# A change to a kernel

A Trainium2 kernel in raw Bass. Each change is traced through the code before it is run; then its result is given, and at the end why.

## The inputs

From the reference program:

~~~python
D_MODEL = 1024
BATCH = 1
SEQ = 2048
DEPTH = 1
DEC_BATCH = 8
DEC_SEQ = 4
PAST_LEN = 8192
PAGE_SIZE = 128
PLE_DIM = 256
EPS = 1e-6
A_HEADS = 4
A_DQK = 128
A_DV = 256
A_QK = A_HEADS * A_DQK
A_WIDTH = A_HEADS * A_DV
CONV_W = 4
CHUNK = 64
FORGET_BIAS = 3.0
B_HEADS = 8
B_KV = 2
B_HD = 128
B_WIDTH = B_HEADS * B_HD
IDX_HEADS = 8
IDX_DIM = 64
TOPK_MAX = 256
Q_BLOCK = 128
IN_SPLITS = (
    ('a_q', A_QK), ('a_k', A_QK), ('a_v', A_WIDTH), ('a_i', A_HEADS), ('a_f', A_HEADS),
    ('a_o', A_WIDTH), ('a_z', A_WIDTH),
    ('b_q', B_WIDTH), ('b_k', B_KV * B_HD), ('b_v', B_KV * B_HD), ('b_iq', IDX_HEADS * IDX_DIM),
    ('b_ik', IDX_DIM), ('b_iw', IDX_HEADS), ('b_z', B_WIDTH),
    ('g_a', D_MODEL), ('g_b', D_MODEL),
)
IN_COLS = sum(n for _, n in IN_SPLITS)
kernel_name = 'hybrid_mlstm_dsa_parallel_decode_step'
~~~

The reference program's inputs, by name, type and shape:

~~~text
x_prompt: float32 [1, 2048, 1024]
x_sample: float32 [8, 4, 1024]
cache_k: float32 [1, 640, 128, 2, 128]
cache_v: float32 [1, 640, 128, 2, 128]
cache_idx_k: float32 [1, 640, 128, 64]
page_table: int32 [8, 64]
state_C: float32 [1, 8, 4, 256, 128]
state_n: float32 [1, 8, 4, 128]
state_m: float32 [1, 8, 4]
state_conv: float32 [1, 8, 3, 1024]
p_prompt: float32 [1, 1, 2048, 256]
p_sample: float32 [1, 8, 4, 256]
w_in: float32 [1, 1024, 9296]
conv_w: float32 [1, 4, 1024]
conv_b: float32 [1, 1024]
if_bias: float32 [1, 8]
norm_a: float32 [1, 1024]
w_a_proj: float32 [1, 1024, 1024]
w_b_proj: float32 [1, 1024, 1024]
w_out: float32 [1, 1024, 1024]
norm_pre: float32 [1, 1024]
norm_post: float32 [1, 1024]
w_ple: float32 [1, 256, 1024]
w_ple_gate: float32 [1, 1024, 1024]
~~~

## The kernel

This version passes the check below. Parts that the changes do not touch are left out, as marked.

~~~python
import math
from contextlib import ExitStack
import concourse.bass as bass
from concourse import mybir
F32 = mybir.dt.float32
BF16 = mybir.dt.bfloat16
I32 = mybir.dt.int32
U32 = mybir.dt.uint32
ALU = mybir.AluOpType
ACT = mybir.ActivationFunctionType
AX_X = mybir.AxisListType.X
P = 128
D = 1024
KT = D // P
SEQ = 2048
NB = SEQ // P
DB, DT = 8, 4
SR = DB * DT
ROWS = SEQ + SR
NT = NB + 1
G = 5
GW = ROWS // G
# ... lines 23 to 31 left out
PLE = 256
# ... lines 33 to 39 left out
CH = 512
ROW_CHUNKS = [C_BK, C_AV, C_AV + CH]
ROW_UNITS = NT * len(ROW_CHUNKS)
TURN_PAIRS = [C_AO + 256 * n for n in range(4)] + [C_AZ + 256 * n for n in range(4)] + \
    [C_BZ + 256 * n for n in range(4)] + [C_GA + 256 * n for n in range(8)]
R_AV, R_BKV = 0, 2 * CH
# ... lines 46 to 66 left out
def load_norm_operands(sp, c, d, done):
    xt, gcol, sconv = norm_operands(c)
    for n in range(2):
        sp.dma_start(xt[n], prompt_tile(d, n)).then_inc(done, 16)
    sp.dma_start(gcol, d["norm_pre"].rearrange("a (t p) -> (a p) t", p=P)).then_inc(done, 16)
    sp.dma_start(sconv, d["state_conv"].rearrange("a b j c -> (a b j) c")).then_inc(done, 16)
def norm_phase(nc, c, d):
    with ExitStack() as ctx:
        sb = lambda name, shape, dt=F32: ctx.enter_context(nc.sbuf_tensor(name, shape, dt))
        sem = phase_semaphores(nc, ctx, "norm")
        xt, gcol, sconv = norm_operands(c)
        xs = [sb(f"xs{p}", [P, D]) for p in range(2)]
        junk = sb("junk", [P, D])
        ss = sb("ss", [P, 2])
        rt = sb("rt", [P, 2])
        rstd = sb("rstd", [P, 2])
        xps = [ctx.enter_context(nc.psum_tensor(f"xps{p}", [P, 2, 4, P], F32)) for p in range(2)]
        cps = ctx.enter_context(nc.psum_tensor("cps", [P, KT, 24], F32))
        x_loaded = [sem(f"x_loaded{p}") for p in range(2)]
        weights_loaded = sem("weights_loaded")
        squared, rooted, rstd_ready, scaled = sem("squared"), sem("rooted"), sem("rstd_ready"), sem("scaled")
        transposed, evac_a, evac_v = sem("transposed"), sem("evac_a"), sem("evac_v")
        conv_t = sem("conv_t")
        halo = sem("halo")
        def pairs(eng, body):
            for p in range(2):
# ... lines 93 to 126 left out
        def _(act):
# ... lines 128 to 130 left out
                    act.wait_ge(x_loaded[p], 16 * j)
                    act.wait_ge(rstd_ready, n - 1)
                nc.scalar.activation(junk[0:rows, :], xt[p][0:rows, :], ACT.Square,
                                     accum_out=ss[0:rows, p:p + 1]).then_inc(squared, 1)
                act.wait_ge(squared, n + 1)
                nc.scalar.activation(rt[0:rows, p:p + 1], ss[0:rows, p:p + 1], ACT.Sqrt, scale=1.0 / D,
                                     bias=c["eps"][0:rows, 0:1]).then_inc(rooted, 1)
# ... lines 138 to 144 stand in the diff
        @block.vector
        def _(dve):
            dve.wait_ge(conv_t, 1)
            nc.vector.tensor_copy(c["us"][:, :, :, 0:3],
                                  cps[:, :, :].rearrange("p t (b j) -> p t b j", j=3)).then_inc(halo, 1)
            def scale(j, p, rows, warm):
                n = 2 * j + p
                dve.wait_ge(rooted, n + 1)
                if warm:
                    dve.wait_ge(scaled, n - 1)
                nc.vector.reciprocal(rstd[0:rows, p:p + 1], rt[0:rows, p:p + 1]).then_inc(rstd_ready, 1)
                dve.wait_ge(rstd_ready, n + 1)
                if warm:
                    dve.wait_ge(transposed, n - 1)
                nc.vector.tensor_scalar(xs[p][0:rows, :], xt[p][0:rows, :], rstd[0:rows, p:p + 1], None,
                                        ALU.mult).then_inc(scaled, 1)
# ... lines 161 to 169 stand in the diff
            for t in range(KT):
                ins = nc.tensor.transpose(cps[:, t, :], sconv[:, t * P:(t + 1) * P], c["ident"][0:24, 0:24])
            ins.then_inc(conv_t, 1)
            def tile(j, p, rows, warm):
# ... lines 174 to 181 stand in the diff
                ins.then_inc(transposed, 1)
            pairs(pe, tile)
def transposed_projection_phase(nc, c, d):
    with ExitStack() as ctx:
        sb = lambda name, shape, dt=F32: ctx.enter_context(nc.sbuf_tensor(name, shape, dt))
        sem = phase_semaphores(nc, ctx, "transposed_projection")
        wt = c["wt"]
        u = [sb(f"u{p}", [P, 3 + ROWS]) for p in range(2)]
        acc = [c["kT"][:, p, :] for p in range(2)]
        sig = sb("sig", [P, ROWS])
# ... lines 192 to 198 left out
        gi = sb("gi", [4, ROWS])
        ki = sb("ki", [P, ROWS])
# ... lines 201 to 207 left out
        ab, bt, gg = mt, gf[:, 0:SEQ], lf[:, 0:SEQ]
        pg = ctx.enter_context(nc.psum_tensor("pg", [P, G, 512], F32))
        pt = ctx.enter_context(nc.psum_tensor("pt", [P, 3, 512], F32))
# ... lines 211 to 242 left out
        def _(sp):
            def load(j, p, col):
                sp.wait_ge(group_mm, G * (2 * j + p - 1))
                sp.dma_start(wt[p][:, :, :], w_in[:, :, bass.ds(col, P)]).then_inc(w_loaded[p], 16)
# ... lines 247 to 267 left out
            sp.dma_start(d["sg"][1], gi[:, SEQ:ROWS]).then_inc(sample_stored, 16)
            loads(6, 7, C_BQ + 4 * P)
            sp.wait_ge(gate_step, 3 + NB + 1)
            sp.dma_start(d["o_m_prompt"][0, 0].rearrange("(h a) -> h a", a=1), mt[:, SEQ - 1:SEQ]).then_inc(gate_stored, 16)
# ... lines 272 to 297 left out
        def _(pool):
# ... lines 299 to 309 left out
            def store(j, p, conv, warm):
# ... lines 311 to 314 left out
                else:
                    pool.wait_ge(group_out, G * (n + 1))
                    src = u[p][:, 0:ROWS]
# ... lines 318 to 323 left out
        def _(pe):
            def groups(w, bank_free, m, done):
                for g in range(G):
                    bank_free(g)
                    for k in range(KT):
                        ins = nc.tensor.matmul(pg[0:m, g, 0:GW], w[:, k, 0:m], c["xnT"][:, k, g * GW:(g + 1) * GW],
# ... lines 330 to 355 left out
            for x, src in enumerate((mt, gg)):
                for h in range(4):
                    ins = nc.tensor.matmul(pb[:, x, h, :], sel[:, h, :], src[0:4, P - 1:SEQ:P], start=True, stop=True)
# ... lines 359 to 362 left out
            for n in range(NT):
# ... lines 364 to 371 left out
        def _(act):
            act.wait_ge(consts, 16 * 6)
            act.wait_ge(halo0, 2)
            def tile(j, p, conv, warm):
                n = 2 * j + p
                for g in range(G):
                    act.wait_ge(group_mm, G * n + g + 1)
                    if conv:
                        if g == 0 and warm:
                            act.wait_ge(conv_step, STEPS * (n - 1))
                        nc.scalar.copy(u[p][:, 3 + g * GW:3 + (g + 1) * GW], pg[:, g, 0:GW]).then_inc(group_out, 1)
                    else:
                        if g == 0:
                            act.wait_ge(stored[p], 16 * j)
                        nc.scalar.copy(u[p][:, g * GW:(g + 1) * GW], pg[:, g, 0:GW]).then_inc(group_out, 1)
# ... lines 387 to 393 left out
            for g in range(G):
                at = slice(g * GW, (g + 1) * GW)
                act.wait_ge(small_mm, g + 1)
                nc.scalar.copy(ki[0:SMALL_END, at], pg[0:SMALL_END, g, 0:GW]).then_inc(small_out, 1)
# ... lines 398 to 408 left out
            for h in range(2):
                nc.scalar.copy(rows35[:, h * 512:(h + 1) * 512], pt[0:35, h, :]).then_inc(raw_rows, 1)
# ... lines 411 to 416 left out
        def _(dve):
            dve.wait_ge(qs_set, 2)
            dve.wait_ge(consts, 16 * 6)
            def tile(j, p, conv, warm):
# ... lines 421 to 425 left out
                av = a[:, SEQ:ROWS].rearrange("p (b t) -> p b t", t=DT)
                nc.vector.tensor_copy(us[:, n, :, 3:7],
                                      raw[:, 3 + SEQ:3 + ROWS].rearrange("p (b t) -> p b t", t=DT)).then_inc(conv_step, 1)
                nc.vector.tensor_copy(last3[:, n, :], raw[:, SEQ:SEQ + 3]).then_inc(conv_step, 1)
                for k in range(4):
                    wk = cw[:, k, bass.ds(n, 1)]
                    dve.wait_ge(conv_step, STEPS * n + 2 * k + 2)
                    for o, i in ((a[:, 0:SEQ], raw[:, k:k + SEQ]), (av, us[:, n, :, k:k + DT])):
                        if k == 0:
                            ins = nc.vector.tensor_scalar(o, i, wk, cw[:, 4, bass.ds(n, 1)], ALU.mult, ALU.add)
# ... lines 436 to 439 left out
                nc.vector.scalar_tensor_tensor(a, a, qs[:, bass.ds(n, 1)], sig[:, :],
# ... lines 441 to 456 left out
            nc.vector.tensor_copy(lfs[:, :], lf[:, SEQ:ROWS]).then_inc(gate_step, 1)
            nc.vector.tensor_tensor_scan(mt[:, 0:SEQ], lf[:, 0:SEQ], gi[:, 0:SEQ], 0.0, ALU.add, ALU.max).then_inc(gate_step, 1)
# ... lines 459 to 462 left out
            nc.vector.tensor_tensor(gg, bt, mt[:, 0:SEQ], ALU.subtract).then_inc(gate_step, 1)
# ... lines 464 to 492 left out
RING = 4
def projection_events():
    events = [("row", n, m) for n in range(len(ROW_CHUNKS)) for m in range(NT)]
# ... lines 496 to 520 left out
def row_projection_and_topk_phase(nc, c, d):
    with ExitStack() as ctx:
# ... lines 523 to 526 left out
        score = [sb(f"score{p}", [P, SEQ]) for p in range(2)]
        mask = [sb(f"mask{p}", [P, SEQ], BF16) for p in range(2)]
# ... lines 529 to 546 left out
        st_av = kT_flat[:, 0:RING * CH].rearrange("p (n e) -> p n e", n=RING)
        pr = ctx.enter_context(nc.psum_tensor("pr", [P, 4, 512], F32))
        pi = ctx.enter_context(nc.psum_tensor("pi", [P, 2, 2, 512], F32))
# ... lines 550 to 552 left out
        row_mm, row_out = sem("row_mm"), sem("row_out")
        st_stored = [sem(f"st_stored{p}") for p in range(RING)]
# ... lines 555 to 563 left out
        number = {e: v for v, e in enumerate(events)}
        w_in = d["w_in"].rearrange("a (k p) n -> (a p) k n", p=P)
        ROW_AT = (R_BKV, R_AV, R_AV + CH)
        NPAIR = len(TURN_PAIRS)
        def evacuated(kind, n, m):
            return number[kind, n, m] + 1
# ... lines 570 to 576 stand in the diff
            def load_pair(pair):
                col = TURN_PAIRS[pair]
                sp.dma_start(wr[pair % 2][:, :, :], w_in[:, :, col:col + 2 * P]).then_inc(wr_loaded[pair % 2], 16)
            sp.dma_start(w1[:, :, :], w_in[:, :, C_AV:C_AV + CH]).then_inc(row_loaded[0], 16)
            for n in range(3):
                for m in range(NT):
                    unit = NT * n + m
                    rows, slot = tile_rows(m), unit % RING
# ... lines 585 to 590 stand in the diff
                            dst = d[f"o_{name}_sample"].rearrange("a b t k e -> (a b t) (k e)") if m == NB else \
                                d[f"o_{name}_prompt"].rearrange("a b (n q) k e -> (a b n) q (k e)", q=P)[m]
                            sp.dma_start(dst, src[:, lo:lo + 256]).then_inc(st_stored[slot], 16)
                if n == 0:
                    for slot in range(RING):
                        sp.wait_ge(st_stored[slot], stored_rows(slot, NT))
                    for x in range(2):
                        sp.dma_start(w0[x][:, :, :], w_in[:, 4 * x:4 * x + 4, C_AV + CH:C_AV + 2 * CH]).then_inc(row_loaded[1], 16)
                if n == 1:
                    sp.wait_ge(row_mm, 2 * NT)
# ... lines 601 to 603 left out
            for pair in range(NPAIR):
# ... lines 605 to 609 left out
                sp.wait_ge(row_out, evacuated("last", pair, 1))
# ... lines 611 to 618 left out
        def _(pe):
            piece = 0
            for kind, n, *step in schedule:
                if kind == "piece":
# ... lines 623 to 633 left out
                    continue
# ... lines 635 to 637 left out
                if v >= 4:
                    pe.wait_ge(row_out, v - 3)
                if kind == "row":
                    rows = tile_rows(m)
                    skip = 0 if n else KV * HD
                    if m == 0 and n:
                        pe.wait_ge(row_loaded[n - 1], 16 * n)
                    if n == 0:
                        for kv in range(KV):
                            nc.tensor.transpose(pr[0:rows, b, kv * HD:(kv + 1) * HD], kT[:, kv, m * P:m * P + rows],
# ... lines 648 to 653 stand in the diff
                    for k in range(KT):
                        ins = nc.tensor.matmul(pr[:, b, 0:GW], wr[n % 2][:, k, m * P:(m + 1) * P],
                                               c["xnT"][:, k, 4 * GW:5 * GW], start=k == 0, stop=k == KT - 1)
                else:
                    pair, gp = divmod(n, 2)
                    x, y = wr[pair % 2], sc4[pair % 2]
                    g0, g1 = (slice((2 * gp + e) * GW, (2 * gp + e + 1) * GW) for e in range(2))
# ... lines 661 to 667 left out
                    for k in range(4):
                        lo, hi = k, 4 + k
                        lhs, rhs = (
                            (x[:, lo, 0:P], c["xnT"][:, lo, g0]),
                            (y[:, 1, k, :], tc[0][gp][:, k, :]),
                            (x[:, hi, 0:P], c["xnT"][:, hi, g0]),
                            (y[:, 2, k, :], tc[1][gp][:, k, :]),
                            (y[:, 0, k, :], c["xnT"][:, lo, g1]),
                            (y[:, 3, k, :], c["xnT"][:, hi, g1]),
                            (x[:, hi, P:2 * P], tc[2][gp][:, k, :]))[m]
                        ins = nc.tensor.matmul(pr[:, b, 0:GW], lhs, rhs, start=k == 0, stop=k == 3)
                ins.then_inc(row_mm, 1)
        @block.scalar
        def _(act):
# ... lines 682 to 689 left out
            for kind, n, *step in schedule:
                if kind == "piece":
# ... lines 692 to 707 left out
                    continue
                m, = step
                act.wait_ge(row_mm, evacuated(kind, n, m))
                b = number[kind, n, m] % 4
                src = pr[:, b, 0:GW]
                if kind == "row":
                    rows, unit = tile_rows(m), NT * n + m
# ... lines 715 to 720 stand in the diff
                    if m == 0 and n:
                        act.wait_ge(last_stored, 16 * n)
                    if m == 0 and n == 0:
                        for slot in range(RING):
                            act.wait_ge(st_stored[slot], stored_rows(slot, ROW_UNITS))
                    nc.scalar.copy(last[:, m, :], src).then_inc(row_out, 1)
                else:
                    if m == 0:
                        if n >= 2:
                            act.wait_ge(turn_stored[n % 2], 16 * (n // 2))
                        else:
                            for slot in range(RING):
                                act.wait_ge(st_stored[slot], stored_rows(slot, ROW_UNITS))
# ... lines 734 to 739 left out
                    nc.scalar.copy(dst, src).then_inc(row_out, 1)
        @block.gpsimd
        def _(pool):
            def pair_sums(pair):
# ... lines 744 to 746 left out
                if pair < 2:
                    pool.wait_ge(row_mm, 2 * NT if pair == 0 else ROW_UNITS)
# ... lines 749 to 764 left out
            for kind, n, *step in schedule:
                if kind == "prod":
                    m, = step
                    o = out[n % 2]
                    if m:
                        pool.wait_ge(row_out, evacuated("prod", n, m))
                        sums = ((), ((1, o[:, 0, :]),), ((0, extra[0][:, :]),), ((2, o[:, 1, :]),),
                                ((1, o[:, 3, :]), (3, o[:, 2, :])), ((1, extra[1][:, :]),), ((2, extra[0][:, :]),))[m]
                        for e, (slot, term) in enumerate(sums):
# ... lines 774 to 776 left out
                            nc.gpsimd.tensor_tensor(o[:, slot, :], o[:, slot, :], term, ALU.add).then_inc(added, 1)
                    if m == 6 and n % 2 == 0 and n // 2 + 1 < NPAIR:
                        pair_sums(n // 2 + 1)
                    continue
                if kind == "row":
                    m, = step
                    if (n, m) == (2, NT - 1):
                        pair_sums(0)
                        pool.wait_ge(row_mm, ROW_UNITS)
                        for gp in range(2):
                            b11, b12 = [c["xnT"][:, 0:4, (2 * gp + e) * GW:(2 * gp + e + 1) * GW] for e in range(2)]
                            pool.wait_ge(t_step, 6)
                            nc.gpsimd.tensor_tensor(b12, b12, b11, ALU.subtract).then_inc(t1_ready, 1)
                    continue
                if kind == "last":
                    continue
# ... lines 793 to 825 left out
        def _(dve):
# ... lines 827 to 829 left out
            for gp in range(2):
                (b11, b12), (b21, b22) = [[c["xnT"][:, 4 * h:4 * h + 4, (2 * gp + e) * GW:(2 * gp + e + 1) * GW]
# ... lines 832 to 919 left out
def prompt_mixing_phase(nc, c, d, first, load_first, inputs, load_inputs, load_memory, early):
    with ExitStack() as ctx:
        sb = lambda name, shape, dt=F32: ctx.enter_context(nc.sbuf_tensor("mix_" + name, shape, dt))
        sem = phase_semaphores(nc, ctx, "prompt_mixing")
        ps = lambda name, shape: ctx.enter_context(nc.psum_tensor("mix_" + name, shape, F32))
        kT = sb("kT", [P, KV, SEQ])
# ... lines 926 to 953 left out
        mk = [sb(f"mk{p}", [P, SEQ], BF16) for p in range(2)]
        prob = [early[:, 0:SEQ], early[:, SEQ:2 * SEQ], sb("prob2", [P, SEQ])]
# ... lines 956 to 966 left out
        slot = ps("slot", [P, 2, 1024])
# ... lines 968 to 1004 left out
        def _(sp):
            def load_m(i):
# ... lines 1007 to 1010 left out
                for dst, src in ((aqk[p][:, :, :, :], d["qt"][0:8, :, rows].rearrange("(a t) p q -> p a t q", a=2)),
                                 (av[p][:, :, 0:DV], d["r"][rows, 0:D].rearrange("q (h e) -> q h e", h=AH)),
                                 (gb[p][:, :, :], d["g_scr"][0:1, :, rows].to_broadcast([P, AH, P]))):
# ... lines 1014 to 1033 left out
            sp.dma_start(sq, d["qt"][T_BQ:T_BK, :, SEQ:ROWS].rearrange("t p s -> p t s")).then_inc(s_loaded, 16)
            sp.dma_start(kTn, d["qt"][T_BK:T_IQ, :, SEQ:ROWS].rearrange("t p s -> p t s")).then_inc(s_loaded, 16)
            sp.dma_start(vn[0:SR, :], d["r"][SEQ:ROWS, R_BKV + 256:R_BKV + 512]).then_inc(s_loaded, 16)
# ... lines 1037 to 1051 left out
        def _(pool):
# ... lines 1053 to 1062 left out
            def mask_decay(i):
                p = i % 2
                pool.wait_ge(m_loaded[p], 48 * (i // 2 + 1))
                nc.gpsimd.tensor_tensor(gb[p][:, :, :], gb[p][:, :, :],
                                        c["future"][:, :].unsqueeze(1).to_broadcast([P, AH, P]), ALU.add).then_inc(gb_ready, 1)
            def gather(j):
# ... lines 1069 to 1073 left out
                for half in range(2):
                    pool.indirect_dma_start(out=kvg[j % KS][:, half, :], out_offset=None,
                                            in_=d[cache].rearrange("a n s k e -> (a n s) (k e)"),
                                            in_offset=bass.IndirectOffsetOnAxis(ap=c["rowid"][:, half, r:r + 1], axis=0)
# ... lines 1078 to 1084 left out
            for e in events:
# ... lines 1086 to 1101 left out
                if e == ("V", SR - 1):
                    pool.wait_ge(v_out, SR)
                    pool.dma_start(d["ybt"][:, :, SEQ:ROWS].rearrange("t p s -> p t s"), soT).then_inc(soT_stored, 16)
# ... lines 1105 to 1112 left out
        def _(pe):
# ... lines 1114 to 1125 left out
            for e in events:
                kind, i, p = e[0], e[1], e[1] % 2
                if kind == "S":
# ... lines 1129 to 1132 left out
                    for q, (lo, width) in enumerate(pieces((i + 1) * P)):
                        s = take_slot((*e, q))
                        for a, m in pieces(width, 512):
                            ins = mm(slot[:, s, a:a + m], bq[p][:, hd, :], kT[:, hd // 4, lo + a:lo + a + m], start=True, stop=True)
# ... lines 1137 to 1204 left out
                elif kind == "M1":
                    pe.wait_ge(m_loaded[p], 48 * (i // 2 + 1))
                    s = take_slot(e)
                    for hh in range(AH):
                        ins = mm(slot[:, s, hh * P:(hh + 1) * P], aqk[p][:, 1, hh, :], aqk[p][:, 0, hh, :], start=True, stop=True)
# ... lines 1210 to 1214 left out
                elif kind == "M2":
# ... lines 1216 to 1218 left out
                    for x in range(2):
                        s = take_slot((*e, x))
                        for y in range(2):
                            ins = mm(slot[:, s, 512 * y:512 * y + DV1], aqk[p][:, 0, 2 * x + y, :], cT[:, 2 * x + y, :],
                                     start=True, stop=True)
                        ins.then_inc(slot_mm, 1)
                elif kind == "M3":
                    after_slot(pe, ("M1", i))
                    for x in range(2):
                        s = take_slot((*e, x))
                        for y in range(2):
                            ins = mm(slot[:, s, 512 * y:512 * y + DV1], sd[:, 2 * x + y, :], av[p][:, 2 * x + y, :],
                                     start=True, stop=True)
                        ins.then_inc(slot_mm, 1)
                elif kind == "M4":
                    after_bank(pe, ("M1", i))
                    for x in range(2):
                        s = take_slot((*e, x))
                        for y in range(2):
                            ins = mm(slot[:, s, 512 * y:512 * y + DV1], kw[:, 2 * x + y, :], av[p][:, 2 * x + y, :],
# ... lines 1239 to 1243 left out
            for hh in range(AH):
                for x in range(2):
                    turn(slot[:, hh // 2, (hh % 2 * 2 + x) * P:(hh % 2 * 2 + x + 1) * P], cT[:, hh, x * P:(x + 1) * P], c["ident"][:, :])
            turn(pb[0:4, 0:P], cT[:, :, DV], c["ident"][:, :]).then_inc(last_t, 1)
        def copy_groups(act, i, hd):
            for q in range(key_groups(i)):
# ... lines 1250 to 1254 left out
                nc.scalar.copy(probT[:, t0:t1, hd % 4, :],
# ... lines 1256 to 1265 left out
        def _(act):
            act.wait_ge(par_loaded, 16)
            for e in events:
# ... lines 1269 to 1278 left out
                elif kind == "O":
# ... lines 1280 to 1284 left out
                    nc.scalar.copy(oT[n % 2][:, :, :], po[:, :].rearrange("p (g q) -> p g q", g=4)).then_inc(oT_ready, 1)
                elif kind == "K":
# ... lines 1287 to 1289 left out
                    nc.scalar.copy(skT[p], pb[:, :].rearrange("p (k s) -> p k s", k=KV)).then_inc(s_kT, 1)
# ... lines 1291 to 1295 left out
                elif kind == "V":
                    act.wait_ge(v_mm, i + 1)
                    nc.scalar.copy(soT[:, :, i], pb[:, p * BH:(p + 1) * BH]).then_inc(v_out, 1)
# ... lines 1299 to 1306 left out
                elif kind == "M2":
# ... lines 1308 to 1311 left out
                    for x in range(2):
                        s = slot_filled(act, (*e, x))
                        for y in range(2):
                            ins = nc.scalar.activation(inter[:, 2 * x + y, :], slot[:, s, 512 * y:512 * y + DV1], ACT.Copy,
# ... lines 1316 to 1328 left out
            for x in range(2):
                nc.scalar.copy(cout[:, 2 * x:2 * x + 2, :, :],
                               slot[:, x, 0:512].rearrange("p (h x e) -> p h x e", h=2, x=2)).then_inc(last_out, 1)
            nc.scalar.copy(dmat[0:4, 0, 0:P], pb[0:4, 0:P]).then_inc(last_out, 1)
        @block.vector
        def _(dve):
# ... lines 1335 to 1345 left out
            for e in events:
                kind, i, p = e[0], e[1], e[1] % 2
                if kind == "S":
                    hd = e[2]
                    b = (BH * i + hd) % AHEAD
                    for q, (lo, width) in enumerate(pieces((i + 1) * P)):
# ... lines 1352 to 1359 left out
                        nc.vector.tensor_tensor_reduce(out=prob[b][:, lo:lo + width], in0=slot[:, s, 0:width],
# ... lines 1361 to 1382 left out
                elif kind == "C":
                    dve.wait_ge(s_score, i + 1)
                    bank = pb[:, :].rearrange("p (k s) -> p k s", k=KV)
                    other = sx[:, :, 0:TOPK] if i else c["sbias"][:, 0:TOPK].unsqueeze(1).to_broadcast([P, KV, TOPK])
# ... lines 1387 to 1391 left out
                elif kind == "W" and i == 0:
                    dve.wait_ge(st.sem, st["new"])
                    nc.vector.tensor_tensor(sx[:, :, TOPK:TOPK + SR], pb[:, 0:KV * SR].rearrange("p (k s) -> p k s", k=KV),
                                            c["sbias"][:, TOPK:TOPK + SR].unsqueeze(1).to_broadcast([P, KV, SR]), ALU.add
# ... lines 1396 to 1416 left out
                elif kind == "M1":
# ... lines 1418 to 1421 left out
                    nc.vector.tensor_tensor(sd[:, :, :], slot[:, s, 0:512].rearrange("p (h q) -> p h q", h=AH),
                                            dmat[:, :, :], ALU.mult).then_inc(slot_free[s], 1)
                elif kind == "M3":
# ... lines 1425 to 1427 left out
                    for x in range(2):
                        s = slot_filled(dve, (*e, x))
                        after_slot(dve, ("M2", i, x))
                        nc.vector.tensor_tensor(h[:, 2 * x:2 * x + 2, :], inter[:, 2 * x:2 * x + 2, :],
                                                slot[:, s, :].rearrange("p (h e) -> p h e", h=2)[:, :, 0:DV1],
# ... lines 1433 to 1438 left out
                elif kind == "M4":
                    for x in range(2):
                        s = slot_filled(dve, (*e, x))
                        for y in range(2):
                            hh = 2 * x + y
                            ins = nc.vector.scalar_tensor_tensor(cT[:, hh, :], cT[:, hh, :], c["wp"][:, i, hh:hh + 1],
                                                                 slot[:, s, 512 * y:512 * y + DV1], ALU.mult, ALU.add)
# ... lines 1446 to 1469 left out
def gather_pages(pool, d, o, q):
    return pool.indirect_dma_start(out=o[f"pages{q % 2}"][:, :], out_offset=None,
                                   in_=d["cache_idx_k"].rearrange("a n s e -> (a n) (s e)"),
                                   in_offset=bass.IndirectOffsetOnAxis(ap=o["ptab"][:, q:q + 1].bitcast(U32), axis=0)
                                   ).then_inc(o["paged"][q % 2], 16)
def sample_index_projection_phase(nc, c, d, o):
    with ExitStack() as ctx:
# ... lines 1477 to 1485 left out
        x, xs, junk = (sb(n, [SR, D]) for n in ("x", "xs", "junk"))
        stat = sb("stat", [SR, 3])
        gcol = sb("gcol", [P, KT])
        xT = sb("xT", [P, KT, SR])
        w = sb("w", [P, KT, NC])
        px = ctx.enter_context(nc.psum_tensor("sp_px", [P, KT, SR], F32))
        pq = ctx.enter_context(nc.psum_tensor("sp_pq", [P, 5, SR], F32))
        pw = ctx.enter_context(nc.psum_tensor("sp_pw", [SR, IH], F32))
        pwc = ctx.enter_context(nc.psum_tensor("sp_pwc", [P, GATHERS], F32))
# ... lines 1495 to 1501 left out
        def _(sp):
# ... lines 1503 to 1506 left out
            sp.dma_start(gcol[:, :], d["norm_pre"].rearrange("a (t p) -> (a p) t", p=P)).then_inc(loaded, 16)
# ... lines 1508 to 1524 left out
        def _(act):
# ... lines 1526 to 1531 left out
            for e in range(2):
                nc.scalar.copy(iqd[64:128, :, 1, e:IH:2, :].rearrange("p b h t -> p h b t"),
                               pq[64 * e:64 * e + 64, 0:4, :].rearrange("p h (b t) -> p h b t", t=DT)).then_inc(operands, 1)
        @block.vector
        def _(dve):
# ... lines 1537 to 1540 left out
            nc.vector.tensor_scalar(xs[:, :], x[:, :], stat[:, 2:3], None, ALU.mult).then_inc(scaled, 1)
            dve.wait_ge(turned, 1)
            dve.wait_ge(loaded, 32)
            nc.vector.tensor_tensor(xT[:, :, :], px[:, :, :], gcol[:, :].unsqueeze(2).to_broadcast([P, KT, SR]), ALU.mult
# ... lines 1545 to 1564 left out
            for b in range(2):
                nc.vector.tensor_tensor(iwx[:, b, :, :, :], pw[:, :].unsqueeze(1).unsqueeze(3).to_broadcast([SR, 2, IH, DT]),
                                        member[:, DT * b:DT * b + DT].unsqueeze(1).unsqueeze(2).to_broadcast([SR, 2, IH, DT]),
# ... lines 1568 to 1575 left out
        def _(pe):
            pe.wait_ge(ident_step, 2)
            pe.wait_ge(scaled, 1)
            for k in range(KT):
                ins = nc.tensor.transpose(px[:, k, :], xs[:, k * P:(k + 1) * P], c["ident"][0:SR, 0:SR])
# ... lines 1581 to 1594 left out
def sample_index_phase(nc, c, d, o):
    with ExitStack() as ctx:
        sb = lambda name, shape, dt=F32: ctx.enter_context(nc.sbuf_tensor("si_" + name, shape, dt))
        sem = phase_semaphores(nc, ctx, "sample_index")
        ps = lambda name, shape: ctx.enter_context(nc.psum_tensor("si_" + name, shape, F32))
# ... lines 1600 to 1618 left out
        def copy_keys(eng, copy, half, n):
# ... lines 1620 to 1622 left out
            copy(keys[n % 2][:, 4 * half:4 * half + 4, :],
                 pt[:, half, :].rearrange("p (k s) -> p k s", k=4)).then_inc(keys_out[half], 1)
        def copy_scores(eng, copy, e, n):
# ... lines 1626 to 1630 left out
            copy(dst, p2[64 * e:64 * e + 64, n % 2, 0:256].rearrange("r (k p) -> r k p", k=8)).then_inc(score_out[e], 1)
# ... lines 1632 to 1713 left out
        def _(act):
            act.wait_ge(zeroed, 6)
            for q in range(GATHERS):
# ... lines 1717 to 1722 left out
                copy_keys(act, nc.scalar.copy, 0, NG * q)
                for g in range(NG):
# ... lines 1725 to 1730 left out
                    if g + 1 < NG:
                        copy_keys(act, nc.scalar.copy, 0, n + 1)
                    copy_scores(act, nc.scalar.copy, 0, n)
# ... lines 1734 to 1754 left out
def sample_selection(nc, c, d, sb, sem, bank):
# ... lines 1756 to 1783 left out
    def load(sp):
        sp.dma_start(score[:, 0:SEG_PAST], d["ss_scr"][:, :, 0:SEG_PAST].rearrange("s r k -> (s r) k")).then_inc(loaded, 16)
        sp.dma_start(score[3 * SR:P, SEG_PAST:SEG], d["ss_scr"][3, :, SEG_PAST:SEG]).then_inc(loaded, 16)
        for s in range(4):
            sp.dma_start(ptab[SR * s:SR * (s + 1), :],
                         d["page_table"][:, SEG_PAGES * s:SEG_PAGES * (s + 1)].unsqueeze(1).to_broadcast([DB, DT, SEG_PAGES])
# ... lines 1790 to 1811 left out
    def finish(dve):
# ... lines 1813 to 1817 left out
        for q in range(TOPK // ONE):
            cols = slice(ONE * q, ONE * q + ONE)
            link(nc.vector.tensor_tensor(one[:, :, :], pfl[:, 0, cols].unsqueeze(2).to_broadcast(shape),
                                         iota[:, :].unsqueeze(1).to_broadcast(shape), ALU.is_equal))
            link(nc.vector.tensor_tensor(one[:, :, :], one[:, :, :], ptf[:, :].unsqueeze(1).to_broadcast(shape), ALU.mult))
# ... lines 1823 to 1843 left out
        link(nc.vector.tensor_tensor(bnew, bm[:, :].unsqueeze(2).to_broadcast([SR, DB, DT]),
                                     seln[:, :].unsqueeze(1).to_broadcast([SR, DB, DT]), ALU.mult))
        link(nc.vector.tensor_scalar(bnew, bnew, -1.0, -NEG, ALU.add, ALU.mult))
        nc.vector.tensor_copy(expand[:, :, :], c["ident"][0:SR, 0:SR].unsqueeze(2).to_broadcast([SR, SR, 4])
# ... lines 1848 to 1861 left out
def sample_memory_inputs(nc, c, d, ctx):
# ... lines 1863 to 1872 left out
    def load(sp):
        sp.dma_start(qk[:, :, :, :], d["qt"][0:8, :, SEQ:ROWS].rearrange("(a t) p s -> p a t s", a=2)).then_inc(loaded, 16)
        sp.dma_start(vr[:, :, :].rearrange("p h e -> p (h e)"), d["r"][SEQ:ROWS, 0:D]).then_inc(loaded, 16)
        sp.dma_start(m0[:, :], d["state_m"][0].rearrange("b h -> h b")).then_inc(loaded, 16)
        sp.dma_start(n8[:, :, :].rearrange("p h e -> p (h e)"), d["state_n"][0].rearrange("b h e -> b (h e)")).then_inc(loaded, 16)
        for b in range(DB):
            rows = slice(DT * b, DT * b + DT)
            sp.dma_start(m0r[rows, :], d["state_m"][0, b:b + 1, :].to_broadcast([DT, AH])).then_inc(loaded, 16)
            sp.dma_start(nr[rows, :, :].rearrange("p h e -> p (h e)"),
                         d["state_n"][0, b:b + 1].rearrange("b h e -> b (h e)").to_broadcast([DT, AH * P])).then_inc(loaded, 16)
# ... lines 1883 to 1886 left out
def sample_memory_phase(nc, c, d, inputs, early):
    with ExitStack() as ctx:
        sb = lambda name, shape, dt=F32: ctx.enter_context(nc.sbuf_tensor("sm_" + name, shape, dt))
        sem = phase_semaphores(nc, ctx, "sample_memory")
        ps = lambda name, shape: ctx.enter_context(nc.psum_tensor("sm_" + name, shape, F32))
# ... lines 1892 to 1920 left out
        pr = ps("pr", [P, 512])
# ... lines 1922 to 1932 left out
        update_bank = (pa, pr)
        block = ctx.enter_context(nc.Block())
        @block.sync
        def _(sp):
# ... lines 1937 to 1953 left out
            sp.dma_start(d["y"][SEQ:ROWS, 0:D], ya[:, :, :].rearrange("p h e -> p (h e)")).then_inc(stored, 16)
# ... lines 1955 to 1975 left out
        def _(dve):
# ... lines 1977 to 1981 left out
            step(nc.vector.tensor_copy(last[:, :, :], id32[:, :, DT - 1:DT].to_broadcast([SR, DB, DT])), "last")
# ... lines 1983 to 1999 left out
            dve.wait_ge(t.sem, t["rows"])
# ... lines 2001 to 2009 left out
            step(nc.vector.tensor_tensor(wpx[:, :, :], wpr[:, :].unsqueeze(1).to_broadcast([SR, DB, AH]),
                                         last[:, :, 0:1].to_broadcast([SR, DB, AH]), ALU.mult), "wpx")
# ... lines 2012 to 2015 left out
            nc.vector.tensor_copy(wp8[:, :], pr[0:DB, 0:AH])
            step(nc.vector.tensor_copy(wpb[:, :, :], pr[:, 32:64].rearrange("p (b h) -> p b h", b=DB)), "wpb")
# ... lines 2018 to 2026 left out
            def decay(hh):
                dve.wait_ge(c_used, DB * (hh + 1))
                state = C[:, :, hh, :, :].rearrange("p b x e -> p b (x e)")
                step(nc.vector.tensor_tensor(state, state, wpb[:, :, hh:hh + 1].to_broadcast([P, DB, 2 * P]), ALU.mult),
# ... lines 2031 to 2052 left out
            step(nc.vector.tensor_tensor(n8[:, :, :], n8[:, :, :], wp8[:, :].unsqueeze(2).to_broadcast([DB, AH, P]), ALU.mult), "n0")
# ... lines 2054 to 2064 left out
        def _(act):
# ... lines 2066 to 2076 left out
            def rows():
# ... lines 2078 to 2082 left out
                step(nc.scalar.copy(kq[:, 1, :, :], pn[0:SR, 1, :].rearrange("p (h e) -> p h e", h=AH)), "q")
# ... lines 2084 to 2086 left out
            for n in range(AH * DB):
# ... lines 2088 to 2090 left out
                nc.scalar.copy(cT[n % 2][:, :, :], pc[n % 2][:, 0:2 * P].rearrange("p (x e) -> p x e", x=2)).then_inc(c_out, 1)
# ... lines 2092 to 2113 left out
        def _(pe):
# ... lines 2115 to 2118 left out
                ins.then_inc(t.sem, t.step("rows"))
# ... lines 2120 to 2138 left out
            def spread():
                pe.wait_ge(v.sem, v["wpx"])
                nc.tensor.matmul(pr[:, 32:64], ones[:, :], wpx[:, :, :].rearrange("p b h -> p (b h)"), start=True, stop=True)
                nc.tensor.matmul(pr[0:DB, 0:AH], last[:, :, 0], wpr[:, :], start=True, stop=True).then_inc(t.sem, t.step("wpb"))
# ... lines 2143 to 2202 left out
def merge_events():
    events = []
    for g in range(G):
        for m in range(KT):
            events.append(("unit", KT * 2 * g + m))
            if m in (1, 3, 5, 6):
                events.append(("turn", PIECES * g + (1, 3, 5, 6).index(m)))
        for m in range(KT):
            events.append(("unit", KT * (2 * g + 1) + m))
# ... lines 2212 to 2225 left out
        rows = [("E", q, 0)]
# ... lines 2227 to 2252 left out
def output_phase(nc, c, d, first, early):
    with ExitStack() as ctx:
# ... lines 2255 to 2294 left out
        xs, mts, npost_s, gsum = late(PLE), late(KT, SR), late(PLE), late(P)
        peTs, pe_s = mts[:, 0:2, :], xTs[0:SR, :, :].rearrange("p a b -> p (a b)")
        U = [ctx.enter_context(nc.psum_tensor(f"out_u{j}", [P, 2, 512], F32)) for j in range(4)]
# ... lines 2298 to 2332 left out
        def _(sp):
# ... lines 2334 to 2381 left out
            sp.dma_start(npost[:, :], d["norm_post"][0:1, :].to_broadcast([P, D])).then_inc(npost_loaded, 16)
# ... lines 2383 to 2391 left out
            sp.dma_start(mts, d["mt"][:, :, SEQ:ROWS].rearrange("k p s -> p k s")).then_inc(sample_loaded, 16)
            for c4 in range(4):
                strip, cols = slice(SR * c4, SR * c4 + SR), slice(PLE * c4, PLE * (c4 + 1))
                sp.dma_start(xs[strip, :], d["x_sample"].rearrange("b t c -> (b t) c")[:, cols]).then_inc(sample_loaded, 16)
                sp.dma_start(npost_s[strip, :], d["norm_post"][0:1, cols].to_broadcast([SR, PLE])).then_inc(sample_loaded, 16)
# ... lines 2397 to 2412 left out
        def _(pool):
# ... lines 2414 to 2431 left out
            for kind, e, *_ in events:
# ... lines 2433 to 2440 left out
                elif kind == "unit":
# ... lines 2442 to 2472 left out
            for c4 in range(4):
                pool.dma_start(d["y_sample"].rearrange("b t c -> (b t) c")[:, PLE * c4:PLE * (c4 + 1)],
                               xs[SR * c4:SR * c4 + SR, :]).then_inc(sample_stored, 16)
            store(PAIRS - 1)
        @block.tensor
        def _(pe):
            for kind, e, *_ in events:
# ... lines 2480 to 2488 left out
                elif kind == "unit":
# ... lines 2490 to 2514 left out
            def strips(v, lhs, w, wt):
                for k in range(KT):
                    for c4 in range(4):
                        cols = slice(PLE * (c4 % 2), PLE * (c4 % 2 + 1))
                        block = w[:, k, PLE * c4:PLE * (c4 + 1)] if c4 < 2 or k >= KT // 2 else wt[:, 0, k, cols]
                        ins = nc.tensor.matmul(bank(v)[SR * c4:SR * c4 + SR, 0:PLE], lhs(k), block,
                                               start=k == 0, stop=k == KT - 1 and c4 < 2)
                for k in range(KT // 2):
                    for c4 in (2, 3):
                        ins = nc.tensor.matmul(bank(v)[SR * c4:SR * c4 + SR, 0:PLE], lhs(k),
                                               w[:, k, PLE * (c4 - 2):PLE * (c4 - 1)], start=False, stop=k == KT // 2 - 1)
                return ins
            for v, (kind, q, j) in enumerate(entries):
# ... lines 2528 to 2587 left out
                elif kind == "sample_turn":
                    pe.wait_ge(sample_step, 3)
                    for k in range(2):
                        ins = nc.tensor.transpose(bank(v)[:, k * P:(k + 1) * P], xs[:, k * P:(k + 1) * P], c["ident"][:, :])
# ... lines 2592 to 2594 left out
                else:
                    wait_freed(pe, "sample_rows", 0, 0)
                    for k in range(2):
                        for c4 in range(4):
                            ins = nc.tensor.matmul(bank(v)[SR * c4:SR * c4 + SR, 0:PLE], peTs[:, k, :],
                                                   wp[:, k, PLE * c4:PLE * (c4 + 1)], start=k == 0, stop=k == 1)
                ins.then_inc(entry_mm, 1)
        @block.scalar
        def _(act):
# ... lines 2604 to 2654 left out
            for v, (kind, q, j) in enumerate(entries):
                src = bank(v)
                if evacuations((kind, q, j))[0] == "act":
                    act.wait_ge(entry_mm, v + 1)
                    if kind == "O":
# ... lines 2660 to 2664 left out
                        ins = nc.scalar.copy(out_rows[q][:, 0, 0:512], src)
                    elif kind == "G":
                        act.wait_ge(*((y_ready, 2 * q) if q else (x1_ready, 2)))
                        ins = nc.scalar.copy(gate_rows[:, 0, 0:512], src)
                    elif kind == "X":
                        i, h = divmod(j, 2)
                        ins = nc.scalar.copy(xT[:, 4 * h:4 * h + 4, i * P:(i + 1) * P], src.rearrange("p (k q) -> p k q", k=4))
# ... lines 2672 to 2698 left out
        def _(dve):
# ... lines 2700 to 2750 left out
            for c4 in (0, 1):
                nc.vector.tensor_copy(gsum[:, SR * c4:SR * c4 + SR], gsum[:, 2 * SR:3 * SR]).then_inc(sum_ready, 1)
# ... lines 2753 to 2772 left out
            for v, (kind, q, j) in enumerate(entries):
                src = bank(v)
                if evacuations((kind, q, j))[0] == "dve":
# ... lines 2776 to 2792 left out
                    else:
# ... lines 2794 to 2796 left out
                        nc.vector.tensor_tensor(xs, xs, os[:, :], ALU.add).then_inc(sample_step, 2)
# ... lines 2798 to 2805 left out
                if (kind, q, j) == ("G", 3, 5):
# ... lines 2807 to 2813 left out
                    nc.vector.tensor_tensor(xs, xs, os[:, :], ALU.add).then_inc(sample_step, 1)
# ... lines 2815 to 2830 left out
        top.enter_context(nc.allow_non_contiguous_dma(reason="a few small vectors are loaded by column"))
# ... lines 2832 to 2899 left out
~~~

## The check

Each version is built for the chip and then run in the instruction-level simulator with its race detector on. The run must end, and the outputs must be finite and agree with the reference within bounds. A version can fail by a data race, a semaphore race, a deadlock, NaN or inf, wrong values, a read of memory that it has not written, or a refusal by the build. The simulator fills memory that was never written with NaN and refuses most reads of bytes that still belong to an earlier tile.

## Change 1, to the kernel above

~~~diff
--- before.py
+++ after.py
@@ -138,7 +138,7 @@
             def copies(j, p, rows):
                 n = 2 * j + p
                 act.wait_ge(transposed, n + 1)
-                for k in range(KT // 2):
+                for k in range(2):
                     nc.scalar.activation(c["xnT"][:, k, bass.ds(n * P, rows)], xps[p][:, k // 4, k % 4, 0:rows],
                                          ACT.Copy, scale=gcol[:, k:k + 1]).then_inc(evac_a, 1)
             staggered(act, statistics, copies)
@@ -161,9 +161,10 @@
             def copies(j, p, rows):
                 n = 2 * j + p
                 dve.wait_ge(transposed, n + 1)
-                for k in range(KT // 2, KT):
-                    nc.vector.tensor_scalar(c["xnT"][:, k, bass.ds(n * P, rows)], xps[p][:, k // 4, k % 4, 0:rows],
-                                            gcol[:, k:k + 1], None, ALU.mult).then_inc(evac_v, 1)
+                src = xps[p][:, :, :, :].rearrange("q a b r -> q (a b) r")
+                nc.vector.tensor_tensor(c["xnT"][:, 2:KT, bass.ds(n * P, rows)], src[:, 2:KT, 0:rows],
+                                        gcol[:, 2:KT].unsqueeze(2).to_broadcast([P, KT - 2, rows]), ALU.mult
+                                        ).then_inc(evac_v, 1)
             staggered(dve, scale, copies)
         @block.tensor
         def _(pe):
@@ -174,8 +175,8 @@
                 n = 2 * j + p
                 pe.wait_ge(scaled, n + 1)
                 if warm:
-                    pe.wait_ge(evac_a, 4 * (n - 1))
-                    pe.wait_ge(evac_v, 4 * (n - 1))
+                    pe.wait_ge(evac_a, 2 * (n - 1))
+                    pe.wait_ge(evac_v, n - 1)
                 for k in range(KT):
                     ins = nc.tensor.transpose(xps[p][:, k // 4, k % 4, 0:rows], xs[p][0:rows, k * P:(k + 1) * P],
                                               c["ident"][0:rows, 0:rows])
@@ -570,7 +571,7 @@
         def pieces_before(t):
             return sum(IH // 2 * len(pieces((b + 1) * P, 512)) for b in blocks[:t])
         def stored_rows(slot, unit):
-            return sum(48 if u < NT else 16 for u in range(slot, unit, RING))
+            return sum(48 if u < NT else 64 if u % NT == NB else 16 for u in range(slot, unit, RING))
         block = ctx.enter_context(nc.Block())
         @block.sync
         def _(sp):
@@ -585,6 +586,11 @@
                     src = st_av[0:rows, slot, :] if n else st_kv[0:rows, slot, :]
                     sp.wait_ge(row_out, unit + 1)
                     at = slice(ROW_AT[n], ROW_AT[n] + CH)
+                    if n and m == NB:
+                        for c4 in range(4):
+                            sp.dma_start(d["r"][SEQ:ROWS, ROW_AT[n] + c4 * P:ROW_AT[n] + c4 * P + P],
+                                         st_av[SR * c4:SR * c4 + SR, slot, 0:P]).then_inc(st_stored[slot], 16)
+                        continue
                     sp.dma_start(d["r"][m * P:m * P + rows, at], src).then_inc(st_stored[slot], 16)
                     if n == 0:
                         for name, lo in (("k", 0), ("v", 256)):
@@ -648,6 +654,11 @@
                                                 c["ident"][:, :])
                     for k in range(KT):
                         w = (wv[:, k, :], w1[:, k, :], w0[k // 4][:, k % 4, :])[n]
+                        if n and m == NB:
+                            for c4 in range(4):
+                                ins = nc.tensor.matmul(pr[SR * c4:SR * c4 + SR, b, 0:P], c["xnT"][:, k, SEQ:ROWS],
+                                                       w[:, P * c4:P * c4 + P], start=k == 0, stop=k == KT - 1)
+                            continue
                         ins = nc.tensor.matmul(pr[0:rows, b, skip:CH], c["xnT"][:, k, m * P:m * P + rows], w,
                                                start=k == 0, stop=k == KT - 1)
                 elif kind == "last":
@@ -715,6 +726,9 @@
                     slot = unit % RING
                     if unit >= RING:
                         act.wait_ge(st_stored[slot], stored_rows(slot, unit))
+                    if n and m == NB:
+                        nc.scalar.copy(st_av[:, slot, 0:P], pr[:, b, 0:P]).then_inc(row_out, 1)
+                        continue
                     dst = st_av[0:rows, slot, :] if n else st_kv[0:rows, slot, :]
                     nc.scalar.copy(dst, pr[0:rows, b, :]).then_inc(row_out, 1)
                 elif kind == "last":
~~~

### Trace

1. The diff, hunk by hunk.
- Norm phase, ACT `copies`: k runs over 0, 1 instead of 0..3. It reads `xps[p]`, writes `c["xnT"]`, and `evac_a` rises by 2 a tile.
- Norm phase, DVE `copies`: four `tensor_scalar` become one `tensor_tensor` over k = 2..7, reading `xps[p]` and `gcol`, writing `xnT[:, 2:8]`. `evac_v` rises by 1 a tile.
- Norm phase, PE `tile`: the waits become `2 * (n - 1)` and `n - 1`.
- Row phase, `stored_rows`: 64 for units with `u % NT == NB` and `u >= NT`.
- Row phase, SP: four DMAs from partition strips of `st_av` for m = 16, n = 1, 2.
- Row phase, PE: four matmuls per k into 32-partition strips of `pr` bank b.
- Row phase, ACT: one 128-partition copy of 128 columns into `st_av`.

2. Norm counts. Tile n uses `xps[n % 2]`, last used by tile n-2. Tiles 0..n-2 are n-1 tiles. ACT has then posted 2(n-1) and DVE n-1. At n = 2 the waits are 2 and 1, and at n = 16 they are 30 and 15, which is exactly what tiles 0..14 give. No deadlock and no early reuse arises from `pe.wait_ge(evac_a, 2 * (n - 1))` and `pe.wait_ge(evac_v, n - 1)`.

3. Coverage and operand shapes. `xps[p]` is [128, 2, 4, 128]. The rearrangement `"q a b r -> q (a b) r"` gives [128, 8, 128], where index k equals (k // 4, k % 4). The slice 2:8, 0:rows is [128, 6, rows]. The output is [128, 6, rows], and the `gcol` broadcast has the same shape. ACT writes k = 0, 1 and DVE writes 2..7, so all eight are written once and the two writes are disjoint. For n = 16, rows is 32, and the transposes write 32 columns of each k, all of which are written before the read. The instruction has one PSUM tensor input and one SBUF input, which the Trainium skill's PSUM page allows. The output is in SBUF. The values are transposed x times `gcol`, as before. `gcol` was already read by DVE in the old lines; the wait for its load is in left-out lines.

4. Banks of `xps[p]`. One partition holds 2 * 4 * 128 * 4 = 4096 bytes, two banks of 2048. k = 0..3 lie in the first bank and k = 4..7 in the second. Before, ACT read k = 0..3 (first bank only) and DVE read k = 4..7 (second bank only). Now ACT reads k = 0, 1 in the first bank and DVE reads k = 2, 3 in that same bank, then k = 4..7. Does anything order them?

5. Tracing the order for tile 0: ACT does `act.wait_ge(transposed, n + 1)`, so `transposed >= 1`. DVE does `dve.wait_ge(transposed, n + 1)`, the same value. Neither printed `copies` waits on `evac_a` or `evac_v`; only PE does. The semaphores between ACT and DVE (`rooted`, `rstd_ready`) belong to the statistics and to `scale`, and precede or interleave with the copies without separating the two evacuations of one tile. Tile 7 is the same with `transposed >= 8`, and tile 16 with 17. The DVE instruction starts at k = 2, so it visits the first bank first, while ACT starts k = 0 there on the same increment. The partitions are 0..127 on both sides, so all four quadrants coincide.

6. Are two reads harmless here? The Trainium skill's page on PSUM ("PSUM — Partial Sum Buffer") says that ScalarE and VectorE on one bank and quadrant at once raise a collision, reads against reads included and disjoint columns included, and that the colliding readers mostly receive wrong data. Disjoint columns therefore do not close the matter, and a semaphore or a different bank is needed. None is printed. This is a PSUM bank conflict that nothing orders. It is not a byte-level race: the two sides only read PSUM, and their SBUF writes are disjoint. A detector that counts only writes would not see it.

7. `stored_rows`. NT = 17 and NB = 16. Unit 16 is below NT and keeps its three DMAs, 48. Unit 33 = 17 + 16 (slot 1) and unit 50 = 34 + 16 (slot 2) each post four DMAs, 64. The test `u % NT == NB` picks 33 and 50 exactly. Unit 37 (slot 1) waits for the sum over 1, 5, .., 33, where 33 now brings 64, equal to what SP posts. SP cannot post for unit 37 until `row_out` passes it, so no later increment can fill the wait. The final `stored_rows(slot, ROW_UNITS)` waits use the same function.

8. SP `continue`. It leaves only the m iteration. The skipped code is the plain store and the `n == 0` branch, which does not apply. The preload steps are outside the m loop. Sources are partitions 32*c4..32*c4+31, columns 0..127, and destinations are columns `ROW_AT[n] + 128*c4`, rows 2048..2079. The four pieces cover 512 columns.

9. PE strips. For c4 the output is partitions 32*c4..+31, columns 0:128 of bank b. Each strip is a quadrant of its own, so by the zero-region rule each `start=k == 0` clears only its own quadrant, and interleaved groups stay intact. The weight slice `w[:, P * c4:P * c4 + P]` is 128 of 512 columns, matching the store. All four use the full K = 128 rows, so they differ in column tile only, not row tile. `continue` advances k, and `ins` leaves the loop as c4 = 3, k = 7. `ins.then_inc(row_mm, 1)` fires on it, and matmuls complete in program order.

10. ACT copy. `pr[:, b, 0:P]` has all 128 partitions written by step 9. The write to `st_av[:, slot, 0:P]` follows the wait on `stored_rows(slot, unit)`, so the DMAs of unit 29 (slot 1) or 46 (slot 2) have finished reading. The `row_out` increment stays one per unit. PE's reuse of bank b waits `row_out >= v - 3`. This part closes.

11. Weighing. The row-phase rewrite holds in count, placement and ordering. The norm-phase counts and values also hold. What remains is step 5: from the first tile on, ACT and DVE are released by the same value of `transposed` into the same bank and quadrants. It recurs in all 17 tiles and comes in the norm phase. The forecast is a PSUM bank conflict found as a race. The doubt is whether the detector treats two reads as one.

Verdict before the run: it fails with a data race (chance of passing: 40 in 100).

### Result

The version failed with a data race.

~~~text
PsumBankConflict: PSUM bank conflict (core 0): Activation READ(xps0) and the earlier DVE READ(xps0) both use PSUM bank 0, partitions 0-31, and nothing orders them: the earlier instruction is DVE instruction #126 and engine Activation is only synchronized with DVE instructions through #123.
Prior Instruction I-1782 : DVE TensorTensor wait:S[norm_transposed]>=1 out=[dt.float32@xnT_set+4160:[[16640, 128], [2080, 6], [1, 128]]] in=[dt.float32@xps0_set+256:[[1024, 128], [1, 768]], dt.float32@kT_set+3074:[[4160, 128], [1, 6], [0, 128]]] op=AluOpType.mult  update:S[norm_evac_v]++1
Current Instruction I-1691 : ACT Activation wait:S[norm_transposed]>=1 out=[dt.float32@xnT_set:[[16640, 128], [1, 128]]] in=[dt.float32@xps0_set:[[1024, 128], [1, 128]], 0, dt.float32@kT_set+3072:[[4160, 128], [1, 1]], 0] func=ActivationFunctionType.Copy  update:S[norm_evac_a]++1
~~~

## Trying a fix

Step 5 found this fault. In the message, DVE #126 (I-1782) and ACT I-1691 both wait only `norm_transposed` >= 1 and read `xps0` bank 0; #123 is an older ordering point. One engine must wait for the other's evacuation of the tile.

~~~diff
--- before.py
+++ after.py
@@ -162,4 +162,5 @@
                 n = 2 * j + p
                 dve.wait_ge(transposed, n + 1)
+                dve.wait_ge(evac_a, 2 * (n + 1))
                 src = xps[p][:, :, :, :].rearrange("q a b r -> q (a b) r")
                 nc.vector.tensor_tensor(c["xnT"][:, 2:KT, bass.ds(n * P, rows)], src[:, 2:KT, 0:rows],
~~~

After tile n ACT has posted 2(n+1), so DVE reads bank 0 only after both ACT copies. ACT returns to `xps[p]` two tiles later, through PE's wait on `evac_v`. ACT's copies need `transposed`, hence only `scale` of tile n, which precedes DVE's copies, so no cycle is likely, though `staggered` is left out. The row phase has not yet been reached by the check; its counts hold in steps 7 to 10. Chance of passing: 85 in 100.

The patched version passed the check.

The run confirms that the added wait orders the two reads and makes no deadlock; the patched version was not run on a chip. It cures the fault, giving up the overlap of the DVE read, its bank 1 part included, with Activation's copies of that tile. "hence only `scale` of tile n" is false: PE also waits `evac_v, n - 1`, so DVE's copies of tile n-2 count. Those copies come before tile n's copies on DVE, so they close no cycle. How the left-out `staggered` orders the calls was a guess, marked likely.

## Why change 1 failed

The deciding rule is in the Trainium skill's PSUM page, and the checker applied it: two engines must not access one bank and quadrant at once, reads included. Before the change, the split at `KT // 2` fell on the bank boundary and protected these lines without a wait. The page reports collision errors and wrong data on trn2, so a chip run would be exposed when the reads overlap; the result here is the simulator's.

The trace in hindsight. The forecast was right, and for the real cause. Steps 4 to 6 decided it. Step 5's claim that `rooted` and `rstd_ready` do not separate the copies leaned on the left-out `staggered`; the message confirms it for the reported pair, which belongs to tile 0. That the conflict recurs in all 17 tiles, as step 11 has it, is not shown by the run. Step 3 left the `gcol` wait to left-out lines. The closing doubt, whether the checker treats two reads as a conflict, is settled: it does. The patched version passed with the row-phase strips and the changed `stored_rows` untouched, which agrees with steps 7 to 10 in the simulator.

To carry over. When work on one PSUM tile is re-split between ScalarE and VectorE, convert each engine's range to bytes and banks. If one bank falls to both on the same 32-partition quadrant and nothing orders the accesses, directly or through another engine, it is a conflict even when both only read and their columns are disjoint. The same holds for a TensorE write against either engine.
